# A change to a kernel

A Trainium2 kernel in raw Bass. Each change is traced through the code before it is run; then its result is given, and at the end why.

## The inputs

From the reference program:

~~~python
D_MODEL = 1024
BATCH = 1
SEQ = 1024
DEPTH = 2
DEC_BATCH = 8
DEC_SEQ = 1
PAST_LEN = 8192
PAGE_SIZE = 128
N_EVEN = (DEPTH + 1) // 2
N_ODD = DEPTH // 2
CHUNK = 64
EPS = 1e-6
NEG = -1e30
A_HEADS = 4
A_DK = 128
A_DV = 128
CONV_W = 4
A_QK = A_HEADS * A_DK
A_V = A_HEADS * A_DV
A_CONV_CH = 2 * A_QK + A_V
B_HEADS = 4
B_DK = 128
B_DV = 128
B_QK = B_HEADS * B_DK
B_V = B_HEADS * B_DV
ROPE_BASE = 10000.0
IN_A = A_CONV_CH + 2 * A_HEADS + A_V + 2 * B_QK + 2 * B_V
MIX_A = A_V + B_V
C_HEADS = 4
C_DK = 128
C_DV = 256
C_QK = C_HEADS * C_DK
C_V = C_HEADS * C_DV
IN_C = 2 * C_QK + 2 * C_V + 2 * C_HEADS
D_FF = 4 * D_MODEL
kernel_name = 'hybrid_gdn_retention_mlstm_step'
~~~

The reference program's inputs, by name, type and shape:

~~~text
x_prompt: float32 [1, 1024, 1024]
x_sample: float32 [8, 1, 1024]
state_conv_a: float32 [1, 8, 3, 1536]
state_delta_a: float32 [1, 8, 4, 128, 128]
state_ret_b: float32 [1, 8, 4, 128, 128]
state_mlstm_C: float32 [1, 8, 4, 128, 256]
state_mlstm_n: float32 [1, 8, 4, 128]
state_mlstm_m: float32 [1, 8, 4]
norm_mix_a: float32 [1, 1024]
w_in_a: float32 [1, 1024, 4104]
w_conv_a: float32 [1, 4, 1536]
a_log: float32 [1, 4]
dt_bias: float32 [1, 4]
gdn_gain: float32 [1, 128]
ret_gain: float32 [1, 128]
w_out_a: float32 [1, 1024, 1024]
norm_mix_c: float32 [1, 1024]
w_in_c: float32 [1, 1024, 3080]
b_gate_c: float32 [1, 8]
mlstm_gain: float32 [1, 256]
w_out_c: float32 [1, 1024, 1024]
norm_ffn: float32 [2, 1024]
w_up: float32 [2, 1024, 4096]
w_down: float32 [2, 4096, 1024]
final_gain: float32 [1024]
~~~

## The kernel

This version passes the check below. Parts that the changes do not touch are left out, as marked.

~~~python
from contextlib import ExitStack, contextmanager
import numpy as np
import concourse.bass as bass
from concourse import mybir
ALU = mybir.AluOpType
ACT = mybir.ActivationFunctionType
F32 = mybir.dt.float32
F32R = mybir.dt.float32r
P = 128
D_MODEL = 1024
SEQ = 1024
NB = 8
TOK = SEQ + NB
NT = 3
TT = TOK // NT
KC = D_MODEL // P
HEADS = 4
DK = 128
C = 128
# ... lines 20 to 23 left out
GROUPS = D_FF // D_MODEL
EPS = 1e-6
PAST_LEN = 8192
ROPE_BASE = 10000.0
# ... lines 28 to 45 stand in the diff
V_CONV = 48
V_M0 = V_CONV + 48
V_N0 = V_M0 + NB
V_HIST = V_N0 + HEADS * NB
V_ALL = V_HIST + 12 * 3 * NB
# ... lines 51 to 54 left out
class Tally:
    def __init__(self, eng, step):
        self.eng, self.step = eng, step
        self.n, self.names, self.last = {}, {}, None
        self.i, self.per = None, {}
# ... lines 60 to 64 left out
    def made(self, sem):
        key = sem.name
        self.n[key] = self.n.get(key, 0) + 1
        self.last = (sem, key)
        self.at = self._value(key)
        return sem, 1
    def stepped(self):
        return self.made(self.step)
    def settle(self):
        self.eng.wait_ge(self.last[0], self.at)
    def awaited(self, sem, by=1):
        key = "w " + sem.name
        self.n[key] = self.n.get(key, 0) + by
        return sem, self._value(key)
# ... lines 79 to 91 left out
def build(nc, io):
    with ExitStack() as ctx:
        def sem(name):
            return ctx.enter_context(nc.semaphore(name))
        base = (nc.sbuf_base + 31) // 32 * 32
        cursor = [base]
        def place(name, shape, dtype=F32, at=None):
            size = int(np.prod(shape[1:])) * 4
            if at is None:
                at = cursor[0]
                cursor[0] += (size + 31) // 32 * 32
            return nc.alloc_sbuf_tensor_at(name, list(shape), dtype, offset=at)
        R = TOK * 4
        raw = [place(f"w_raw{s}", [P, KC, P]) for s in range(2)]
        w_hi = [place(f"w_hi{s}", [P, KC, P], F32R) for s in range(2)]
        w_lo = [place(f"w_lo{s}", [P, KC, P], F32R) for s in range(2)]
        region = []
        ops = []
# ... lines 110 to 113 left out
        H = place("h", [P, KC, TOK])
        MIX = place("mix", [P, KC, TOK], at=h_at)
        extra = cursor[0]
        SSQ = place("ssq", [P, TOK])
        SQT = place("sq_third", [P, TOK])
        consts = place("consts", [P, K_ALL])
        vec = place("vec", [P, V_ALL])
# ... lines 121 to 123 left out
        convo = place("conv_out_rows", [P, 12, 3 + 3 * NB])
# ... lines 125 to 135 left out
        T_third = place("mlp_t", [P, TT], at=extra)
        U_third = place("mlp_u", [P, TT], at=extra + TT * 4)
        slots = []
        for layer in range(2):
# ... lines 140 to 145 stand in the diff
        rows_c = place("gate_rows_c", [P, TOK], at=h_at + 7 * R)
        ident, ones, causal = (consts[:, k:k + P] for k in (K_ID, K_ONE, K_CAUS))
        PJ = ctx.enter_context(nc.psum_tensor("proj", [P, NT, 512], F32))
        MB = [ctx.enter_context(nc.psum_tensor(f"bank{b}", [P, 512], F32)) for b in range(5)]
        w_loaded = [sem("w_loaded0"), sem("w_loaded1")]
# ... lines 151 to 156 stand in the diff
        state_in, state_final, stored = sem("state_in"), sem("state_final"), sem("stored")
        dve_step, act_step = sem("dve_step"), sem("act_step")
        setup_done = sem("setup_done")
        to_act, to_dve, to_pe = sem("to_act"), sem("to_dve"), sem("to_pe")
        act_to_pe = sem("act_to_pe")
        y_done = sem("y_done")
        full = {r: [sem(f"full_{r}{b}") for b in range(5)] for r in ("dve", "act")}
        drained = {r: [sem(f"drained_{r}{b}") for b in range(5)] for r in ("dve", "act")}
        def third(a, tt):
            return a[:, tt * TT:(tt + 1) * TT]
# ... lines 167 to 174 left out
        XR = {"mix0": 24, "xg1": 48, "hid0": 72, "xg2": 168, "mix1": 192, "xg3": 216, "hid1": 240}
        block = ctx.enter_context(nc.Block())
        @block.sync
        def _(sp):
# ... lines 179 to 185 left out
        def _(pool):
            def split(s, loads, done, free):
# ... lines 188 to 192 left out
                nc.gpsimd.tensor_tensor(w_lo[s][:], raw[s][:], w_hi[s][:].bitcast(F32),
                                        ALU.subtract).then_inc(w_split, 1)
# ... lines 195 to 201 left out
        def _(pe):
            n = Tally(pe, None)
            owner = [None] * 5
            def claim(b, reader):
                if owner[b]:
                    pe.wait_ge(drained[owner[b]][b], n.n["f" + owner[b] + str(b)])
                owner[b] = reader
            def publish(ins, b):
# ... lines 210 to 233 stand in the diff
                pe.wait_ge(ssq_added, 21 * (number + 1))
                for tt in range(NT):
                    claim(tt, "act")
                    publish(nc.tensor.matmul(MB[tt][:, 0:TT], ones, third(SSQ, tt), start=True, stop=True), tt)
            def over_partitions(lhs, src, reader):
# ... lines 239 to 241 left out
            def per_chunk(b, reader, half, f):
                claim(b, reader)
                for q in range(4):
                    last = f(MB[b][:, q * C:(q + 1) * C], 4 * half + q)
# ... lines 246 to 252 left out
            def sample_outer(values):
# ... lines 254 to 256 left out
                for j, v in enumerate(values):
                    last = nc.tensor.transpose(MB[4][0:NB, (j + 1) * P:(j + 2) * P], v, ident)
                publish(last, 4)
            def mixer_ab(s, h, delta):
# ... lines 261 to 341 left out
            def mixer_c(s, h):
# ... lines 343 to 363 left out
                for c in range(NC_):
# ... lines 365 to 374 left out
                    last = mm(MB[2][:, c:c + 1], chunk(QKW, c), ones[:, 0:1], False, True)
# ... lines 376 to 378 left out
                    for j, v in enumerate((chunk(V0, c), chunk(V1, c), ones[:, 0:1])):
                        last = mm(MB[3][:, j * P:j * P + v.shape[1]], chunk(Kd, c), v)
# ... lines 381 to 397 left out
                for j in range(2):
                    yield "outer"
                    pe.wait_ge(*n.awaited(to_pe))
                    for half in range(2):
                        claim(half, "dve")
                        publish(mm(MB[half][:], krow[0:NB, :], s[11][0:NB, half * 512:(half + 1) * 512]), half)
                yield "output"
                pe.wait_ge(*n.awaited(act_to_pe))
                for tt in range(NT):
# ... lines 407 to 416 stand in the diff
                for k in range(KC):
                    tile(t0 + 16 * g + k, (t0 + k) % 2, X)
                for k in range(KC):
                    tile(t0 + 16 * g + 8 + k, (t0 + k) % 2, Y, hid + 24 * g if k == 0 else None)
            def rows_turned(rows, count):
                pe.wait_ge(*n.awaited(to_pe))
                for half in range(2):
                    claim(half, "dve")
                    for q in range(4):
                        last = nc.tensor.transpose(MB[half][:, q * count:(q + 1) * count],
# ... lines 427 to 429 left out
            def projections(t0, count, X):
                for t in range(t0, t0 + count):
                    yield from tile_steps(t, t % 2, X)
            def weave(mixer, following, fill):
                for place in mixer:
                    for _ in range(fill[place]):
                        next(following, None)
                for _ in following:
                    pass
            XA, XB = ops
            pe.wait_ge(setup_done, 1)
            pe.wait_ge(consts_in, 32)
            tile(0, 0, XA, 0, first=True)
            norm_finish(0)
            for _ in projections(T_AB, 4, XA):
                pass
# ... lines 446 to 469 stand in the diff
            n = Tally(v, dve_step)
            tt_, ts_, stt = nc.vector.tensor_tensor, nc.vector.tensor_scalar, nc.vector.scalar_tensor_tensor
            def take(b):
                v.wait_ge(*n.awaited(full["dve"][b]))
                return MB[b]
            def done(b):
                return n.made(drained["dve"][b])
            def step(ins):
                ins.then_inc(*n.stepped())
                n.settle()
            def tell(sem):
                n.settle()
                v.sem_inc(*n.made(sem))
            def drain(t, tt, f):
                v.wait_ge(proj_full, 3 * t + tt + 1)
# ... lines 485 to 500 stand in the diff
            def project_steps(t, dst, scale=None):
                def f(ps, tt):
                    if scale is None:
                        return tt_(third(dst, tt), ps, third(rbc, tt), ALU.mult)
                    return stt(third(dst, tt), ps, scale, third(rbc, tt), ALU.mult, ALU.mult)
                for tt in range(NT):
                    drain(t, tt, f)
                    yield
            def projections(s, t0, u, count):
# ... lines 510 to 535 stand in the diff
                        step(nc.vector.tensor_copy(hi, m))
                        tt_(lo, m, hi.bitcast(F32), ALU.subtract).then_inc(x_ready, 1)
            def sample_outer(vm, j, pairs):
                step(tt_(cut(vm[0:NB, 0:NB * P], NB), rep(vrow[0:NB, j * P:(j + 1) * P], NB),
                         spread(consts[0:NB, K_ID:K_ID + NB], P), ALU.mult))
            def mixer_ab(s, h, delta, unit):
                def gate():
                    v.wait_ge(*n.awaited(to_dve))
                    step(stt(MIX[:, unit, :], s[16][:], 1.0, s[3][:], ALU.add, ALU.mult))
                def conv(x):
                    blk = x * HEADS + h
                    src, dst = s[x], s[4 + x]
# ... lines 548 to 561 left out
                if delta:
# ... lines 563 to 568 left out
                    for c in range(NC_):
                        last = ts_(chunk(s[11], c), chunk(s[7], c), gcol[:, c, h:h + 1], 0.0, ALU.subtract, ALU.min)
# ... lines 571 to 729 left out
            def mixer_c(s, h):
# ... lines 731 to 829 left out
                for half in range(2):
                    ps = take(2 + half)
                    for x in (12, 14):
                        o = chunk(s[x], 4 * half, 4)
                        last = tt_(o, o, ps[:], ALU.mult)
# ... lines 835 to 843 left out
            def mlp(t0, X, Y, number, gain, Xn):
                def up(t, c):
                    for tt in range(NT):
                        drain(t, tt, lambda ps, tt: tt_(T_third[:], ps, third(rbc, tt), ALU.mult))
                        v.wait_ge(proj_drained, 3 * t + tt + 1)
                        step(stt(U_third[:], T_third[:], 0.0, T_third[:], ALU.max, ALU.mult))
                        hi, lo = (y[:, c, tt * TT:(tt + 1) * TT] for y in Y)
                        step(nc.vector.tensor_copy(hi, U_third[:]))
                        tt_(lo, U_third[:], hi.bitcast(F32), ALU.subtract).then_inc(x_ready, 1)
                v.wait_ge(*n.awaited(rbc_ready))
                with n.loop(GROUPS - 1, {dve_step.name: 2 * NT * KC}) as g:
                    for c in range(KC):
                        up(t0 + 16 * g + c, c)
                    for c in range(KC):
                        for tt in range(NT):
                            hh = H[:, c, tt * TT:(tt + 1) * TT]
                            drain(t0 + 16 * g + 8 + c, tt, lambda ps, tt: tt_(hh, hh, ps, ALU.add))
                t1 = t0 + 16 * (GROUPS - 1)
                for c in range(KC):
# ... lines 863 to 869 stand in the diff
            v.wait_ge(consts_in, 32)
            for a, m in ((V_CONV, 48), (V_GDN, 4)):
                last = ts_(vec[:, a:a + m], vec[:, a:a + m], 0.5, None, ALU.mult)
            last.then_inc(setup_done, 1)
# ... lines 874 to 880 stand in the diff
            for tt in range(NT):
                v.wait_ge(proj_full, tt + 1)
                step(tt_(s[12][0:HEADS, tt * TT:(tt + 1) * TT], PJ[0:HEADS, tt, 0:TT], rbc[0:HEADS, tt * TT:(tt + 1) * TT], ALU.mult))
                tt_(rows_a[32:36, tt * TT:(tt + 1) * TT], PJ[32:36, tt, 0:TT],
                    rbc[32:36, tt * TT:(tt + 1) * TT], ALU.mult).then_inc(proj_drained, 1)
            v.wait_ge(proj_drained, NT)
            first = projections(s, T_AB, 0, 4)
            a = s[12][0:HEADS, :]
            ts_(a, a, vec[0:HEADS, V_DTB:V_DTB + 1], None, ALU.add).then_inc(*n.made(to_act))
# ... lines 890 to 898 left out
            ts_(rows_a[32:36, :], rows_a[32:36, :], 0.5, 0.5, ALU.mult, ALU.add).then_inc(*n.made(to_pe))
            for _ in first:
                pass
            for half in range(2):
                ps = take(half)
                nc.vector.tensor_copy(gcol[:, 4 * half:4 * half + 4, :], cut(ps[:, 0:4 * 36], 4)).then_inc(*done(half))
            n.settle()
            tell(to_act)
            v.wait_ge(*n.awaited(to_dve))
            step(stt(negbe[:], negbe[:], -1.0, gcol[:, :, 32:36], ALU.mult, ALU.mult))
            v.wait_ge(mask_in, 32)
# ... lines 910 to 920 stand in the diff
            v.wait_ge(h_spilled, 16 * KC)
            step(nc.vector.memset(rows_c[0:100, :], 0.0))
            I, F, B, Mr = (s[j][0:HEADS, :] for j in (12, 13, 14, 15))
            for tt in range(NT):
                v.wait_ge(proj_full, 3 * T_GC + tt + 1)
                step(tt_(I[:, tt * TT:(tt + 1) * TT], PJ[0:HEADS, tt, 0:TT], rbc[0:HEADS, tt * TT:(tt + 1) * TT], ALU.mult))
                tt_(F[:, tt * TT:(tt + 1) * TT], PJ[32:36, tt, 0:TT], rbc[32:36, tt * TT:(tt + 1) * TT],
                    ALU.mult).then_inc(proj_drained, 1)
            all_drained(T_GC)
            first = projections(s, T_C, 0, 6)
            step(ts_(I, I, vec[0:HEADS, V_BI:V_BI + 1], None, ALU.add))
            ts_(F, F, vec[0:HEADS, V_BF:V_BF + 1], None, ALU.add).then_inc(*n.made(to_act))
# ... lines 933 to 951 left out
            tt_(rows_c[96:100, :], I, B, ALU.subtract).then_inc(*n.made(to_pe))
# ... lines 953 to 956 left out
            for half in range(2):
                ps = take(half)
                nc.vector.tensor_copy(gcol[:, 4 * half:4 * half + 4, HEADS:2 * HEADS], cut(ps[:, 0:400], 4)[:, :, 64:68])
                nc.vector.tensor_copy(gcol[:, 4 * half:4 * half + 4, 0:HEADS],
                                      cut(ps[:, 0:400], 4)[:, :, 96:100]).then_inc(*done(half))
            tell(to_act)
            v.wait_ge(*n.awaited(to_dve))
            v.wait_ge(stored, n.awaited(stored, 48)[1])
# ... lines 965 to 975 stand in the diff
                stt(H[:, c, :], H[:, c, :], vcol(V_GAIN["final"] + c), rbc[:], ALU.mult, ALU.mult).then_inc(y_done, 1)
        @block.scalar
        def _(a):
# ... lines 979 to 981 left out
            def take(b):
                a.wait_ge(*n.awaited(full["act"][b]))
                return MB[b]
            def done(b):
                return n.made(drained["act"][b])
            def step(ins):
                ins.then_inc(*n.stepped())
                n.settle()
            def tell(sem):
                n.settle()
                a.sem_inc(*n.made(sem))
            def rsqrt_of_banks(dst, scale, sig):
                for tt in range(NT):
                    ps = take(tt)
# ... lines 996 to 1018 stand in the diff
                        ps = take(tt)
                        act(third(s[8], tt), ps[:, 0:TT], ACT.Copy).then_inc(*done(tt))
                act(s[16][:], s[3][:], ACT.Tanh, scale=0.5).then_inc(*n.made(to_dve))
                if delta:
                    a.wait_ge(*n.awaited(to_act))
                    act(s[10][:], s[4][:], ACT.Tanh).then_inc(*n.made(to_dve))
                    a.wait_ge(*n.awaited(to_act))
                    act(s[7][:], s[7][:], ACT.Exp)
                    act(s[11][:, 0:SEQ], s[11][:, 0:SEQ], ACT.Exp).then_inc(*n.made(to_dve))
                    a.wait_ge(*n.awaited(to_act))
                    act(s[10][:], s[4][:], ACT.Square).then_inc(*n.made(act_to_pe))
                    a.wait_ge(*n.awaited(to_act))
                    act(s[12][:], s[5][:], ACT.Tanh).then_inc(*n.made(to_dve))
                    a.wait_ge(*n.awaited(to_act))
                    act(s[12][:], s[5][:], ACT.Square).then_inc(*n.made(act_to_pe))
                    a.wait_ge(*n.awaited(to_act))
                    act(s[13][:], s[6][:], ACT.Tanh).then_inc(*n.made(to_dve))
                    nc.scalar.preload_act_table_set(LNEXP)
                    for sq in (10, 12):
                        rsqrt_of_banks(s[sq], 1.0, to_dve)
                    OT = s[6]
                else:
                    for x in range(2):
                        rot = s[(12, 14)[x]]
                        act(rot[0:64, :], s[x][64:128, :], ACT.Copy)
                        act(rot[64:128, :], s[x][0:64, :], ACT.Copy).then_inc(*n.made(to_dve))
                    OT = s[11]
                for c in range(NC_):
# ... lines 1047 to 1060 stand in the diff
                last.then_inc(*n.made(to_dve))
                a.wait_ge(*n.awaited(to_act))
                act(s[11][:, 0:SEQ], s[11][:, 0:SEQ], ACT.Exp)
                for j in (8, 10):
                    act(small[:, j * NB:(j + 1) * NB], small[:, j * NB:(j + 1) * NB], ACT.Exp)
                for tt in range(NT):
                    ps = take(tt)
                    act(third(s[6], tt), ps[:, 0:TT], ACT.Exp).then_inc(*done(tt))
                n.settle()
                tell(to_dve)
                for c in range(NC_):
                    for j, x in enumerate((12, 14)):
# ... lines 1073 to 1078 stand in the diff
                store(io["p_n"][h], S[:, 2 * P:2 * P + 1])
                store(io["s_n"][h], vec[:, V_N0 + h * NB:V_N0 + (h + 1) * NB])
                a.wait_ge(*n.awaited(to_act))
                act(s[10][:], s[12][:], ACT.Square)
                act(s[11][:], s[14][:], ACT.Square).then_inc(*n.made(act_to_pe))
                nc.scalar.preload_act_table_set(LNEXP)
                rsqrt_of_banks(s[10], 1.0 / (2 * P), to_dve)
            a.dma_start(consts[:], io["consts"]).then_inc(consts_in, 16)
            a.dma_start(vec[:], io["vec"]).then_inc(consts_in, 16)
            for c in range(KC):
# ... lines 1089 to 1098 stand in the diff
            a.wait_ge(mask_in, 16)
            a.dma_start(levels[:], io["levels"].rearrange("p (l m) -> p l m", l=LEVELS)).then_inc(mask_in, 16)
            s = slots[0]
            a.wait_ge(*n.awaited(to_act))
# ... lines 1103 to 1107 left out
            act(rows_a[32:36, :], rows_a[32:36, :], ACT.Tanh, scale=0.5).then_inc(*n.made(to_dve))
            a.wait_ge(*n.awaited(to_act))
            act(negbe[:], gcol[:, :, 0:HEADS], ACT.Exp).then_inc(*n.made(to_dve))
            for u in range(2 * HEADS):
                if u == HEADS:
                    a.wait_ge(proj_drained, 3 * (T_AB + 4 * u))
# ... lines 1114 to 1127 stand in the diff
            s = slots[1]
            a.dma_start(s[11][0:HEADS, :], io["scan_mask"]).then_inc(mask_in, 16)
            a.wait_ge(*n.awaited(to_act))
# ... lines 1131 to 1133 left out
            act(t, t, ACT.Ln, bias=eps[0:HEADS, 1:2]).then_inc(*n.made(to_dve))
            a.wait_ge(*n.awaited(to_act))
            store(io["p_m"], s[15][0:HEADS, SEQ - 1:SEQ])
            store(io["s_m"], s[15][0:HEADS, SEQ:TOK])
# ... lines 1138 to 1146 stand in the diff
                a.dma_start(io["y"][c], H[:, c, :]).then_inc(stored, 16)
            total = 16 * (2 * 2 * HEADS + 1 + 2 + 4 * HEADS + KC)
            a.wait_ge(stored, total)
            a.wait_ge(h_spilled, 16 * KC)
def shape_constants():
    f = np.float32
    i = np.arange(P)
    consts = np.zeros((P, K_ALL), f)
    consts[:, K_ID:K_ID + P] = np.eye(P)
# ... lines 1156 to 1182 left out
def kernel(x_prompt, x_sample, state_conv_a, state_delta_a, state_ret_b, state_mlstm_C, state_mlstm_n, state_mlstm_m,
# ... lines 1184 to 1187 left out
    def arr(a):
        return np.asarray(a)
    f = np.float32
    def tiles_of(w, rows, cols):
        w = arr(w)[rows:rows + D_MODEL]
        return [w[:, c:c + P].reshape(KC, P, P).transpose(1, 0, 2) for c in cols]
# ... lines 1194 to 1198 left out
    def mlp_tiles(layer):
        out = []
        for g in range(GROUPS):
# ... lines 1202 to 1219 stand in the diff
    for name, a in (("mix_a", arr(norm_mix_a)[0]), ("ffn0", arr(norm_ffn)[0]), ("mix_c", arr(norm_mix_c)[0]),
                    ("ffn1", arr(norm_ffn)[1]), ("final", arr(final_gain))):
        vec[:, V_GAIN[name]:V_GAIN[name] + KC] = a.reshape(KC, P).T
    vec[:, V_GDN] = arr(gdn_gain)[0]
# ... lines 1224 to 1245 left out
    io = {k: nc.dram_tensor(k, a.shape, F32, kind="ExternalInput").ap() for k, a in ins.items()}
    io.update({k: nc.dram_tensor(k, s, F32, kind="ExternalOutput").ap() for k, s in outs.items()})
    io["h_spill"] = nc.dram_tensor("h_spill", (KC, P, TOK), F32, kind="Internal").ap()
# ... lines 1249 to 1260 left out
    return tuple(np.ascontiguousarray(o) for o in out)
~~~

## The check

Each version is built for the chip and then run in the instruction-level simulator with its race detector on. The run must end, and the outputs must be finite and agree with the reference within bounds. A version can fail by a data race, a semaphore race, a deadlock, NaN or inf, wrong values, a read of memory that it has not written, or a refusal by the build. The simulator fills memory that was never written with NaN and refuses most reads of bytes that still belong to an earlier tile.

## Change 1, to the kernel above

~~~diff
--- before.py
+++ after.py
@@ -28,18 +28,24 @@
 QSCALE = DK ** -0.5
 T_AB = 1
 T_OUTA = T_AB + 2 * HEADS * 4
-T_MLP0 = T_OUTA + KC
+T_MLP0 = T_OUTA + KC + 1
 T_GC = T_MLP0 + GROUPS * 2 * KC
 T_C = T_GC + 1
 T_OUTC = T_C + HEADS * 6
-T_MLP1 = T_OUTC + KC
+T_MLP1 = T_OUTC + KC + 1
 TILES = T_MLP1 + GROUPS * 2 * KC
+KTAIL = (1, 2)
+PARTIAL = ((3, 0, 1, 2), (4, 5, 2, 3))
+ORDER = ((3, 4, 0, 5, 1, 6, 2, 7), (4, 0, 5, 6, 2, 1, 3, 7))
+IN_TURN = tuple(range(KC))
 DELTA_FILL = {"conv q": 20, "conv k": 16, "conv v": 14, "norm": 2, "operands": 8, "level": 0, "scan": 1,
               "state": 1, "residual": 1, "values": 0, "sample": 2, "rows": 2, "outer": 4, "output": 6}
 RETENTION_FILL = {"gate": 5, "rope q": 10, "rope k": 10, "operands": 8, "scan": 8,
                   "state": 4, "sample": 4, "rows": 5, "outer": 6, "output": 8}
 MLSTM_FILL = {"gate 0": 12, "gate 1": 8, "operands": 8, "scan": 10,
               "state": 6, "den": 4, "sample": 8, "rows": 8, "outer": 10, "output": 14}
+MLSTM_LAST_FILL = {"gate 0": 4, "gate 1": 4, "operands": 6, "scan": 6,
+                   "state": 3, "den": 3, "sample": 3, "rows": 4, "outer": 6, "output": 13}
 V_GAIN = {"mix_a": 0, "ffn0": 8, "mix_c": 16, "ffn1": 24, "final": 32}
 V_GDN, V_RET, V_ML = 40, 41, 42
 V_DTB, V_ALOG, V_BI, V_BF = 44, 45, 46, 47
@@ -140,6 +146,10 @@
             r0 = region[1 - layer]
             slots.append([place(f"s{layer}_{i}", [P, TOK], at=r0 + i * R) for i in range(16)]
                          + [place(f"s{layer}_{16 + i}", [P, TOK], at=extra + i * R) for i in range(2)])
+        tail_w = [(place("tail_hi0", [P, 4, P], F32R, at=region[1] + 15 * R),
+                   place("tail_lo0", [P, 4, P], F32R, at=region[1] + 15 * R + 4 * P * 4)),
+                  (place("tail_hi1", [P, 8, P], F32R, at=region[0] + 7 * R),
+                   place("tail_lo1", [P, 8, P], F32R, at=region[0] + 15 * R))]
         ss_c = place("sample_C", [P, NB, 2 * P], at=region[0] + 8 * R)
         levels = place("levels", [P, LEVELS, P], at=h_at + 6 * R)
         rows_a = place("gate_rows_a", [P, TOK], at=h_at + 7 * R)
@@ -151,6 +161,7 @@
         w_hi_done, w_split = sem("w_hi_done"), sem("w_split")
         proj_full, proj_drained = sem("proj_full"), sem("proj_drained")
         x_ready = sem("x_ready")
+        mix_hi, h_added = sem("mix_hi"), sem("h_added")
         sq_made, ssq_added, rbc_ready = sem("sq_made"), sem("ssq_added"), sem("rbc_ready")
         consts_in, h_in = sem("consts_in"), [sem(f"h_in{i}") for i in range(KC)]
         h_spilled, mask_in, bconst_in = sem("h_spilled"), sem("mask_in"), sem("bconst_in")
@@ -210,24 +221,24 @@
                 key = "f" + owner[b] + str(b)
                 n.n[key] = n.n.get(key, 0) + 1
                 ins.then_inc(full[owner[b]][b], 1)
-            def tile(t, slot, X, ready=None, first=False):
-                for _ in tile_steps(t, slot, X, ready, first):
+            def tile(t, slot, X, ready=None, first=False, order=IN_TURN):
+                for _ in tile_steps(t, slot, X, ready, first, order):
                     pass
-            def tile_steps(t, slot, X, ready=None, first=False):
+            def tile_steps(t, slot, X, ready=None, first=False, order=IN_TURN):
                 hi, lo = X
                 pe.wait_ge(w_split, t + 1)
                 for tt in range(NT):
                     if not first:
                         pe.wait_ge(proj_drained, 3 * t + tt - 2)
-                    for k in range(KC):
+                    for at, k in enumerate(order):
                         if ready is not None:
-                            pe.wait_ge(x_ready, ready + 3 * k + tt + 1)
+                            pe.wait_ge(x_ready, ready + 3 * at + tt + 1)
                         for j, (w, x) in enumerate(((w_hi, hi), (w_hi, lo), (w_lo, hi))):
                             last = nc.tensor.matmul(PJ[:, tt, 0:TT], w[slot][:, k, :],
                                                     x[:, k, tt * TT:(tt + 1) * TT],
-                                                    start=(k == 0 and j == 0),
-                                                    stop=(k == KC - 1 and j == 2))
-                        if k == KC - 1:
+                                                    start=(at == 0 and j == 0),
+                                                    stop=(at == len(order) - 1 and j == 2))
+                        if at == len(order) - 1:
                             last.then_inc(proj_full, 1)
                         yield
             def norm_finish(number):
@@ -407,10 +418,36 @@
                     claim(tt, "act")
                     mm(MB[tt][:, 0:TT], ones, third(s[10], tt), True, False)
                     publish(mm(MB[tt][:, 0:TT], ones, third(s[11], tt), False, True), tt)
-            def mlp(t0, X, Y, ready, hid):
+            def out_partial(layer, t0, X, ready):
+                pe.wait_ge(proj_drained, 3 * t0 + 3)
+                pe.sem_inc(proj_full, 3)
+                for j in range(4):
+                    t = t0 + 1 + j
+                    yield from tile_steps(t, t % 2, X, ready if j == 0 else None,
+                                          order=IN_TURN[:KC - KTAIL[layer]])
+            def out_rest(layer, t0, X, ready):
+                hi, lo = X
+                thi, tlo = tail_w[layer]
+                t, kt = t0 + 5, KTAIL[layer]
+                pe.wait_ge(x_ready, ready + 3 * KC)
+                for chunk_ in ORDER[layer]:
+                    if chunk_ not in PARTIAL[layer]:
+                        tile(t, t % 2, X)
+                        t += 1
+                        continue
+                    n0 = PARTIAL[layer].index(chunk_)
+                    for tt in range(NT):
+                        claim(tt, "dve")
+                        for k in range(kt):
+                            for j, (w, x) in enumerate(((thi, hi), (thi, lo), (tlo, hi))):
+                                last = nc.tensor.matmul(MB[tt][:, 0:TT], w[:, k * 4 + n0, :],
+                                                        x[:, KC - kt + k, tt * TT:(tt + 1) * TT],
+                                                        start=(k == 0 and j == 0), stop=(k == kt - 1 and j == 2))
+                        publish(last, tt)
+            def mlp(t0, X, Y, ready, hid, order):
                 with n.loop(GROUPS - 1, {}) as g:
                     for k in range(KC):
-                        tile(t0 + 16 * g + k, (t0 + k) % 2, X, ready if k == 0 else None)
+                        tile(t0 + 16 * g + k, (t0 + k) % 2, X, ready if k == 0 else None, order=order)
                     for k in range(KC):
                         tile(t0 + 16 * g + 8 + k, (t0 + k) % 2, Y, hid + 24 * g if k == 0 else None)
                 g = GROUPS - 1
@@ -446,24 +483,24 @@
             rows_turned(rows_a, 36)
             for u in range(2 * HEADS):
                 mixer = mixer_ab(slots[0], u % HEADS, u < HEADS)
-                following = projections(T_AB + 4 * u + 4, 4 if u < 2 * HEADS - 1 else 0, XA)
+                following = (projections(T_AB + 4 * u + 4, 4, XA) if u < 2 * HEADS - 1
+                             else out_partial(0, T_OUTA, XA, XR["mix0"]))
                 weave(mixer, following, DELTA_FILL if u < HEADS else RETENTION_FILL)
-            for k in range(KC):
-                tile(T_OUTA + k, (T_OUTA + k) % 2, XA, XR["mix0"] if k == 0 else None)
+            out_rest(0, T_OUTA, XA, XR["mix0"])
             norm_finish(1)
-            mlp(T_MLP0, XB, XA, XR["xg1"], XR["hid0"])
+            mlp(T_MLP0, XB, XA, XR["xg1"], XR["hid0"], ORDER[0])
             tile(T_GC, T_GC % 2, XB, XR["xg2"])
             norm_finish(2)
             for _ in projections(T_C, 6, XB):
                 pass
             rows_turned(rows_c, 100)
             for u in range(HEADS):
-                following = projections(T_C + 6 * u + 6, 6 if u < HEADS - 1 else 0, XB)
-                weave(mixer_c(slots[1], u), following, MLSTM_FILL)
-            for k in range(KC):
-                tile(T_OUTC + k, (T_OUTC + k) % 2, XB, XR["mix1"] if k == 0 else None)
+                following = (projections(T_C + 6 * u + 6, 6, XB) if u < HEADS - 1
+                             else out_partial(1, T_OUTC, XB, XR["mix1"]))
+                weave(mixer_c(slots[1], u), following, MLSTM_FILL if u < HEADS - 1 else MLSTM_LAST_FILL)
+            out_rest(1, T_OUTC, XB, XR["mix1"])
             norm_finish(3)
-            mlp(T_MLP1, XA, XB, XR["xg3"], XR["hid1"])
+            mlp(T_MLP1, XA, XB, XR["xg3"], XR["hid1"], ORDER[1])
             norm_finish(4)
         @block.vector
         def _(v):
@@ -485,16 +522,17 @@
                 f(PJ[:, tt, 0:TT], tt).then_inc(proj_drained, 1)
             def vcol(k):
                 return vec[:, k:k + 1]
-            def norm_chunk(c, tt, number, gain, X):
+            def norm_chunk(c, at, tt, number, gain, X, hi_by_act=False):
                 hh = H[:, c, tt * TT:(tt + 1) * TT]
                 if X is not None:
                     hi, lo = (x[:, c, tt * TT:(tt + 1) * TT] for x in X)
-                    step(ts_(hi, hh, vcol(gain + c), None, ALU.mult))
+                    if not hi_by_act:
+                        step(ts_(hi, hh, vcol(gain + c), None, ALU.mult))
                     stt(lo, hh, vcol(gain + c), hi.bitcast(F32), ALU.mult, ALU.subtract).then_inc(x_ready, 1)
                 v.wait_ge(*n.awaited(sq_made))
-                if c:
+                if at:
                     tt_(third(SSQ, tt), third(SSQ, tt), third(SQT, tt), ALU.add).then_inc(ssq_added, 1)
-                    v.wait_ge(ssq_added, 21 * number + 3 * (c - 1) + tt + 1)
+                    v.wait_ge(ssq_added, 21 * number + 3 * (at - 1) + tt + 1)
             def project(t, dst, scale=None):
                 for _ in project_steps(t, dst, scale):
                     pass
@@ -510,26 +548,59 @@
                 order = (3, 0, 1, 2) if count == 4 else (4, 5, 2, 3, 0, 1)
                 for j in range(count):
                     yield from project_steps(t0 + count * u + j, s[order[j]], QSCALE if (count, order[j]) == (6, 1) else None)
-            def weave(mixer, following, fill):
+            def weave(mixer, following, fill, per=KC):
                 steps = 0
                 for place in mixer:
-                    for _ in range((steps + fill[place]) // KC - steps // KC):
+                    for _ in range((steps + fill[place]) // per - steps // per):
                         next(following, None)
                     steps += fill[place]
                 for _ in following:
                     pass
             def all_drained(t):
                 v.wait_ge(proj_drained, 3 * t + 3)
-            def residual(t0, c, number, gain, X, reload=False, wait=True):
-                if reload:
-                    v.wait_ge(h_in[c], 16 * reload)
+            def residual(t, c, at, number, gain, X):
                 for tt in range(NT):
                     hh = H[:, c, tt * TT:(tt + 1) * TT]
-                    drain(t0 + c, tt, lambda ps, tt: tt_(hh, hh, ps, ALU.add))
-                    v.wait_ge(proj_drained, 3 * (t0 + c) + tt + 1)
-                    norm_chunk(c, tt, number, gain, X)
-            def mix_split(X, t_last):
-                for c in range(KC):
+                    drain(t, tt, lambda ps, tt: tt_(hh, hh, ps, ALU.add))
+                    v.wait_ge(proj_drained, 3 * t + tt + 1)
+                    norm_chunk(c, at, tt, number, gain, X)
+            def out_start(layer, t0, X):
+                for c in range(KC - KTAIL[layer]):
+                    v.wait_ge(*n.awaited(mix_hi))
+                    for tt in range(NT):
+                        hi, lo = (x[:, c, tt * TT:(tt + 1) * TT] for x in X)
+                        tt_(lo, MIX[:, c, tt * TT:(tt + 1) * TT], hi.bitcast(F32), ALU.subtract).then_inc(x_ready, 1)
+                    if c == 0:
+                        v.wait_ge(w_split, t0 + 1)
+                        m = 4 * KTAIL[layer]
+                        for dst, src in zip(tail_w[layer], (w_hi, w_lo)):
+                            last = nc.vector.tensor_copy(dst[:], src[t0 % 2][:, 0:m, :].bitcast(F32))
+                        step(last)
+                        v.sem_inc(proj_drained, 3)
+            def out_partial(s, layer, t0):
+                for j in range(4):
+                    dst = s[PARTIAL[layer][j]]
+                    for tt in range(NT):
+                        drain(t0 + 1 + j, tt, lambda ps, tt: nc.vector.tensor_copy(third(dst, tt), ps))
+                        yield
+            def out_rest(s, layer, t0, number, gain, X, loads):
+                t = t0 + 5
+                for at, c in enumerate(ORDER[layer]):
+                    v.wait_ge(h_in[c], 16 * loads)
+                    if c not in PARTIAL[layer]:
+                        residual(t, c, at, number, gain, X)
+                        t += 1
+                        continue
+                    for tt in range(NT):
+                        ps = take(tt)
+                        hh, part = H[:, c, tt * TT:(tt + 1) * TT], third(s[c], tt)
+                        tt_(part, part, ps[:, 0:TT], ALU.add).then_inc(*done(tt))
+                        n.settle()
+                        tt_(hh, hh, part, ALU.add).then_inc(*n.made(h_added))
+                        n.settle()
+                        norm_chunk(c, at, tt, number, gain, X)
+            def mix_split(X, layer):
+                for c in range(KC - KTAIL[layer], KC):
                     for tt in range(NT):
                         hi, lo = (x[:, c, tt * TT:(tt + 1) * TT] for x in X)
                         m = MIX[:, c, tt * TT:(tt + 1) * TT]
@@ -863,7 +934,7 @@
                     up(t1 + c, c)
                 v.wait_ge(x_ready, XR["hid0" if number == 2 else "hid1"] + 24 * GROUPS)
                 for c in range(KC):
-                    residual(t1 + 8, c, number, gain, Xn)
+                    residual(t1 + 8 + c, c, c, number, gain, Xn)
             XA, XB = ops
             nc.vector.memset(eps[:, 0:1], EPS)
             nc.vector.memset(eps[:, 1:2], 1.0)
@@ -874,7 +945,7 @@
             for c in range(KC):
                 v.wait_ge(h_in[c], 16)
                 for tt in range(NT):
-                    norm_chunk(c, tt, 0, V_GAIN["mix_a"], XA)
+                    norm_chunk(c, c, tt, 0, V_GAIN["mix_a"], XA, hi_by_act=True)
             s = slots[0]
             step(nc.vector.memset(rows_a[0:36, :], 0.0))
             v.wait_ge(*n.awaited(rbc_ready))
@@ -910,11 +981,14 @@
             for u in range(2 * HEADS):
                 all_drained(T_AB + 4 * u + 3)
                 tell(to_act)
-                following = projections(s, T_AB, u + 1, 4) if u < 2 * HEADS - 1 else iter(())
-                weave(mixer_ab(s, u % HEADS, u < HEADS, u), following, DELTA_FILL if u < HEADS else RETENTION_FILL)
-            mix_split(XA, T_OUTA - 1)
-            for c in range(KC):
-                residual(T_OUTA, c, 1, V_GAIN["ffn0"], XB, reload=2)
+                mixer = mixer_ab(s, u % HEADS, u < HEADS, u)
+                if u < 2 * HEADS - 1:
+                    weave(mixer, projections(s, T_AB, u + 1, 4), DELTA_FILL if u < HEADS else RETENTION_FILL)
+                else:
+                    out_start(0, T_OUTA, XA)
+                    weave(mixer, out_partial(s, 0, T_OUTA), RETENTION_FILL, KC - KTAIL[0])
+            mix_split(XA, 0)
+            out_rest(s, 0, T_OUTA, 1, V_GAIN["ffn0"], XB, 2)
             mlp(T_MLP0, XB, XA, 2, V_GAIN["mix_c"], XB)
             s = slots[1]
             v.wait_ge(*n.awaited(rbc_ready))
@@ -965,11 +1039,13 @@
             for u in range(HEADS):
                 all_drained(T_C + 6 * u + 5)
                 tell(to_act)
-                following = projections(s, T_C, u + 1, 6) if u < HEADS - 1 else iter(())
-                weave(mixer_c(s, u), following, MLSTM_FILL)
-            mix_split(XB, T_OUTC - 1)
-            for c in range(KC):
-                residual(T_OUTC, c, 3, V_GAIN["ffn1"], XA, reload=3)
+                if u < HEADS - 1:
+                    weave(mixer_c(s, u), projections(s, T_C, u + 1, 6), MLSTM_FILL)
+                else:
+                    out_start(1, T_OUTC, XB)
+                    weave(mixer_c(s, u), out_partial(s, 1, T_OUTC), MLSTM_LAST_FILL, KC - KTAIL[1])
+            mix_split(XB, 1)
+            out_rest(s, 1, T_OUTC, 3, V_GAIN["ffn1"], XA, 3)
             mlp(T_MLP1, XA, XB, 4, V_GAIN["final"], None)
             v.wait_ge(*n.awaited(rbc_ready))
             for c in range(KC):
@@ -996,23 +1072,38 @@
                     act(third(dst, tt), ps[:, 0:TT], ACT.Ln, bias=eps[:, 0:1], scale=scale).then_inc(*done(tt))
                 n.settle()
                 act(dst[:], dst[:], ACT.Exp, scale=-0.5).then_inc(*n.made(sig))
-            def squares(c, tt, number):
+            def squares(c, at, tt, number):
                 hh = H[:, c, tt * TT:(tt + 1) * TT]
-                if c >= 2:
-                    a.wait_ge(ssq_added, 21 * number + 3 * (c - 2) + tt + 1)
-                act(third(SQT if c else SSQ, tt), hh, ACT.Square).then_inc(sq_made, 1)
-            def norm_of(t0, number, after=None):
-                for c in range(KC):
+                if at >= 2:
+                    a.wait_ge(ssq_added, 21 * number + 3 * (at - 2) + tt + 1)
+                act(third(SQT if at else SSQ, tt), hh, ACT.Square).then_inc(sq_made, 1)
+            def norm_of(t0, number, after=None, layer=None):
+                t = t0
+                for at, c in enumerate(IN_TURN if layer is None else ORDER[layer]):
+                    partial = layer is not None and c in PARTIAL[layer]
                     for tt in range(NT):
-                        a.wait_ge(proj_drained, 3 * (t0 + c) + tt + 1)
-                        squares(c, tt, number)
+                        if partial:
+                            a.wait_ge(*n.awaited(h_added))
+                        else:
+                            a.wait_ge(proj_drained, 3 * t + tt + 1)
+                        squares(c, at, tt, number)
+                    t += not partial
                     if after:
                         after(c)
                 rsqrt_of_banks(rbc, 1.0 / D_MODEL, rbc_ready)
             def store(dst, src):
                 a.dma_start(dst, src).then_inc(stored, 16)
-            def mixer_ab(s, h, delta):
+            def mix_high(layer, X):
+                for c in range(KC - KTAIL[layer]):
+                    act(X[0][:, c, :], MIX[:, c, :], ACT.Copy).then_inc(mix_hi, 1)
+            def reload(src, base, chunks):
+                for c in chunks:
+                    a.wait_ge(x_ready, base + 3 * c + 3)
+                    a.dma_start(H[:, c, :], src[c]).then_inc(h_in[c], 16)
+            def mixer_ab(s, h, delta, start=None, midway=None):
                 a.wait_ge(*n.awaited(to_act))
+                if start:
+                    start()
                 a.dma_start(s[9][:, 0:NB * P], io["state_a" if delta else "state_b"][h]).then_inc(state_in, 16)
                 if delta:
                     for tt in range(NT):
@@ -1047,14 +1138,18 @@
                     ps = take(2)
                     act(chunk(OT, c), ps[:, 0:C], ACT.Copy).then_inc(*done(2))
                 n.settle()
+                if midway:
+                    midway()
                 a.wait_ge(*n.awaited(to_act))
                 store(io["s_state_a" if delta else "s_state_b"][h], s[9][:, 0:NB * P])
                 store(io["p_state_a" if delta else "p_state_b"][h], S[:, 0:P])
                 act(s[12][:], OT[:], ACT.Square).then_inc(*n.made(act_to_pe))
                 nc.scalar.preload_act_table_set(LNEXP)
                 rsqrt_of_banks(s[12], 1.0 / DK, to_dve)
-            def mixer_c(s, h):
+            def mixer_c(s, h, start=None, midway=None):
                 a.wait_ge(*n.awaited(to_act))
+                if start:
+                    start()
                 a.dma_start(ss_c[:], io["state_c"][h].rearrange("p (b v) -> p b v", b=NB)).then_inc(state_in, 16)
                 for j in range(2):
                     last = act(s[16 + j][:], s[4 + j][:], ACT.Tanh, scale=0.5)
@@ -1073,6 +1168,8 @@
                         ps = take(j)
                         act(chunk(s[x], c), ps[:, 0:C], ACT.Copy).then_inc(*done(j))
                 tell(to_dve)
+                if midway:
+                    midway()
                 a.wait_ge(*n.awaited(to_act))
                 store(io["s_state_c"][h].rearrange("p (b v) -> p b v", b=NB), ss_c[:])
                 store(io["p_state_c"][h], S[:, 0:2 * P])
@@ -1089,10 +1186,13 @@
                 a.dma_start(H[:, c, :], io["x"][c]).then_inc(h_in[c], 16)
             a.dma_start(slots[0][11][0:HEADS, :], io["scan_mask"]).then_inc(mask_in, 16)
             a.wait_ge(setup_done, 1)
+            XH = ops[0][0]
             for c in range(KC):
                 a.wait_ge(h_in[c], 16)
                 for tt in range(NT):
-                    squares(c, tt, 0)
+                    act(XH[:, c, tt * TT:(tt + 1) * TT], H[:, c, tt * TT:(tt + 1) * TT], ACT.Copy,
+                        scale=vec[:, V_GAIN["mix_a"] + c:V_GAIN["mix_a"] + c + 1])
+                    squares(c, c, tt, 0)
             nc.scalar.preload_act_table_set(LNEXP)
             rsqrt_of_banks(rbc, 1.0 / D_MODEL, rbc_ready)
             a.wait_ge(x_ready, 24)
@@ -1114,14 +1214,14 @@
                     a.dma_start(s[4][:], io["cos"]).then_inc(bconst_in, 16)
                     a.dma_start(s[5][:], io["sin"]).then_inc(bconst_in, 16)
                     a.dma_start(s[8][:, 0:8 * P], io["retention"]).then_inc(bconst_in, 16)
-                mixer_ab(s, u % HEADS, u < HEADS)
-            def reload(src, base):
-                for c in range(KC):
-                    a.wait_ge(x_ready, base + 3 * c + 3)
-                    a.dma_start(H[:, c, :], src[c]).then_inc(h_in[c], 16)
-            reload(io["x"], XR["mix0"])
+                if u < 2 * HEADS - 1:
+                    mixer_ab(s, u % HEADS, u < HEADS)
+                else:
+                    mixer_ab(s, u % HEADS, False, lambda: mix_high(0, ops[0]),
+                             lambda: reload(io["x"], XR["mix0"], [c for c in ORDER[0] if c < KC - KTAIL[0]]))
             store(io["conv_rows"], convo[:].rearrange("p a b -> p (a b)"))
-            norm_of(T_OUTA, 1)
+            reload(io["x"], XR["mix0"], range(KC - KTAIL[0], KC))
+            norm_of(T_OUTA + 5, 1, layer=0)
             def spill(c):
                 a.dma_start(io["h_spill"][c], H[:, c, :]).then_inc(h_spilled, 16)
             norm_of(T_MLP0 + 16 * (GROUPS - 1) + 8, 2, spill)
@@ -1138,9 +1238,13 @@
             a.wait_ge(*n.awaited(to_act))
             act(gcol[:, :, HEADS:2 * HEADS], gcol[:, :, HEADS:2 * HEADS], ACT.Exp).then_inc(*n.made(to_dve))
             for u in range(HEADS):
-                mixer_c(s, u)
-            reload(io["h_spill"], XR["mix1"])
-            norm_of(T_OUTC, 3)
+                if u < HEADS - 1:
+                    mixer_c(s, u)
+                else:
+                    mixer_c(s, u, lambda: mix_high(1, ops[1]),
+                            lambda: reload(io["h_spill"], XR["mix1"], [c for c in ORDER[1] if c < KC - KTAIL[1]]))
+            reload(io["h_spill"], XR["mix1"], range(KC - KTAIL[1], KC))
+            norm_of(T_OUTC + 5, 3, layer=1)
             norm_of(T_MLP1 + 16 * (GROUPS - 1) + 8, 4)
             for c in range(KC):
                 a.wait_ge(y_done, c + 1)
@@ -1202,18 +1306,26 @@
             out += tiles_of(w_up[layer], 0, range(g * D_MODEL, (g + 1) * D_MODEL, P))
             out += tiles_of(w_down[layer], g * D_MODEL, range(0, D_MODEL, P))
         return out
+    def out_tiles(w, layer):
+        tail = np.zeros((P, KC, P), f)
+        for k in range(KTAIL[layer]):
+            for j, c in enumerate(PARTIAL[layer]):
+                r = (KC - KTAIL[layer] + k) * P
+                tail[:, 4 * k + j] = w[r:r + P, c * P:(c + 1) * P]
+        full = [c for c in ORDER[layer] if c not in PARTIAL[layer]]
+        return [tail] + tiles_of(w, 0, [c * P for c in (*PARTIAL[layer], *full)])
     wa, wc = arr(w_in_a)[0], arr(w_in_c)[0]
     tiles = [gate_tile(wa, 1536, 1540)]
     for h in range(HEADS):
         tiles += tiles_of(wa, 0, [1544 + h * P, h * P, 512 + h * P, 1024 + h * P])
     for h in range(HEADS):
         tiles += tiles_of(wa, 0, [3592 + h * P, 2056 + h * P, 2568 + h * P, 3080 + h * P])
-    tiles += tiles_of(arr(w_out_a)[0], 0, range(0, D_MODEL, P)) + mlp_tiles(0)
+    tiles += out_tiles(arr(w_out_a)[0], 0) + mlp_tiles(0)
     tiles += [gate_tile(wc, 3072, 3076)]
     for h in range(HEADS):
         tiles += tiles_of(wc, 0, [2048 + 2 * h * P, 2048 + (2 * h + 1) * P, 1024 + 2 * h * P, 1024 + (2 * h + 1) * P,
                                   h * P, 512 + h * P])
-    tiles += tiles_of(arr(w_out_c)[0], 0, range(0, D_MODEL, P)) + mlp_tiles(1)
+    tiles += out_tiles(arr(w_out_c)[0], 1) + mlp_tiles(1)
     assert len(tiles) == TILES
     w_all = np.stack(tiles).reshape(TILES, P, KC * P)
     vec = np.zeros((P, V_ALL), f)
~~~

### Trace

1. Hunks in order.
- Constants: T_MLP0 and T_MLP1 gain one tile each; KTAIL, PARTIAL, ORDER, IN_TURN and MLSTM_LAST_FILL appear.
- Memory: tail_w aliases slots[0][15], slots[1][7] and slots[1][15].
- Semaphores: mix_hi and h_added.
- PE: tile_steps takes an order; out_partial and out_rest (banks MB[0..2]) are new; mlp takes an order.
- PE main: the last mixer of each layer is woven with out_partial.
- Vector: norm_chunk gains `at` and `hi_by_act`; weave gains `per`; residual is reworked; out_start, out_partial, out_rest and a shorter mix_split are new.
- Vector main: the first norm passes `hi_by_act=True`.
- ACT: squares and norm_of take positions; mix_high, reload, start and midway are added; the opening loop writes XH.
- Host: out_tiles builds a tail tile plus eight others.

2. Tile numbering. With GROUPS = 4, T_OUTA = 33 and T_MLP0 = 42. Tile 33 is the tail, 34 to 37 the partials (t0+1+j), and 38 to 41 the full ones (t = t0+5 onward). The host emits `[tail] + tiles_of(...)` over PARTIAL and then the non-partial chunks of ORDER, which is nine. T_GC = 106, T_C = 107, T_OUTC = 131, T_MLP1 = 140, TILES = 204. TILES is even, as 202 was. The indices agree on both sides.

3. Does the tail tile keep the slot protocol? Before the last layer-0 mixer Vector waits on proj_drained at 3*32+3 = 99. out_start waits for w_split 34, copies 4 (or 8) blocks, settles, and adds 3, giving 102. PE waits for `3 * t0 + 3` = 102 and only then adds 3 to proj_full. All 99 earlier proj_full increments must be complete for Vector to have reached 99. Neither semaphore has two unordered incrementers here. The pool's free condition is in lines left out, so it is not judged.

4. Do the tail bytes fit? tail_hi0 and tail_lo0 take 2048 B each, 4096 in total, against R = 4128. Each layer-1 piece is 4096 B in one slot. Whether a mixer touches s[15] or s[7] in the last unit is in left-out lines. XB's lo chunk 7 lands on slots[0][15], but it is last in ORDER[0], after chunk 2's tail matmuls have been taken. For layer 1, XA's hi chunk 7 lands on slots[1][7] and its lo chunk 7 on slots[1][15], again last.

5. Partial sums: s[c] holds chunk c's partial, and XB hi chunk c has the same bytes. out_rest adds the bank into `part`, settles, adds into H, settles, and only then norm_chunk overwrites that third. This is ordered on Vector by its own semaphore waits.

6. Could the last mixer's weave deadlock? PE places `fill` steps at 7 per third and Vector drains `(steps + fill) // 7` thirds. PE's wait for third T needs third T-3 drained, which Vector has done by the same place. out_start needs mix_hi from ACT, which runs `start()` right after the same to_act that Vector tells beforehand. Its x_ready increments are 21, from 24 to 45; PE's greatest wait in out_partial is 24+18+3 = 45. mix_split brings it to 48, as `ready + 3 * KC` asks. No cycle appears in the printed lines.

7. H aliases MIX. Does reload overwrite MIX too early? Reload of chunk c waits for `base + 3 * c + 3`, which comes after Vector's lo for that chunk, itself after mix_hi for it. Chunk 3 waits for 36. Chunk 7 (and chunk 6 in layer 1) waits for the later mix_split. The reuse is ordered.

8. Banks in out_rest: claim(tt, "dve") waits for the previous owner's drain, and Vector's take and done pair one to one. norm_finish then claims for ACT behind those drains. h_added is awaited once per third by ACT. The mlp's `order=ORDER[...]` matches the sequence in which x_ready is raised.

9. Now the first norm. ACT runs, for each c and tt:
`act(XH[:, c, ...], H[...], ACT.Copy, scale=vec[...])`, with no then_inc, followed by `squares(c, c, tt, 0)`, whose Square carries `.then_inc(sq_made, 1)`. A [P, 1] scale pointer is something the Trainium skill's ScalarE page allows. Both gains are in vec, behind setup_done.

10. Which wait orders Vector's read of XH? norm_chunk with hi_by_act skips the `step(ts_(hi, ...))` and goes directly to
`stt(lo, hh, vcol(gain + c), hi.bitcast(F32), ALU.mult, ALU.subtract).then_inc(x_ready, 1)`.
Only after it comes `v.wait_ge(*n.awaited(sq_made))`. First trip, c = 0, tt = 0: Vector has waited for consts_in and `h_in[0]` at 16. Both are met by DMA completions, not by ACT's compute. It has itself raised setup_done, which ACT waits for before its first Copy. So Vector's read of XH[:, 0, 0:344] has no edge from ACT's write.

11. Do later trips differ? At (0, 1) Vector has seen sq_made = 1, which covers ACT's Copy for (0, 0) only; the Copy for (0, 1) is issued after that increment. A middle trip, (3, 1), is the 11th piece: sq_made has been awaited up to 10. The last, (7, 2), has been awaited to 23 and needs 24. ssq_added is raised by Vector itself and supplies no edge. Every one of the 24 pieces is read one wait too early. The Trainium skill's overview states that engines are independent processors synchronised only through semaphores, so nothing implicit helps.

12. What values would result? XH has not been written before this, so a Vector read that wins the timing takes NaN into lo; x_ready then also releases PE onto hi. That is the value-side symptom of the same missing edge. The missing edge itself exists on every schedule, and a race detector sees the unordered write and read pair at the first chunk.

13. Weighing. The tail tile, partial sums, reload and counts hold in the printed lines, with mixer use of s[15] and s[7] unseen. The unordered XH access between ACT and Vector comes near the kernel's start, before any of those. The forecast is a data race on the XA hi operand, ahead of a NaN or unwritten-read report.

Verdict before the run: it fails with a data race (chance of passing: 3 in 100).

### Result

The version read memory that it had not written, or went out of bounds.

~~~text
RuntimeError: Attempt to read data for sbuf tensor x_hi0_55 (id: 12) accessed memory that's uninitialized
~~~

## Trying a fix

Steps 10 and 11 found it: `x_hi0_55` (id 12) is the hi half of XA, read by the `stt` before its `sq_made` wait. The uninitialized read of step 12 came first. The repair must await `sq_made` before that read, exactly once per piece.

~~~diff
--- before.py
+++ after.py
@@ -527,8 +527,11 @@
                 if X is not None:
                     hi, lo = (x[:, c, tt * TT:(tt + 1) * TT] for x in X)
-                    if not hi_by_act:
+                    if hi_by_act:
+                        v.wait_ge(*n.awaited(sq_made))
+                    else:
                         step(ts_(hi, hh, vcol(gain + c), None, ALU.mult))
                     stt(lo, hh, vcol(gain + c), hi.bitcast(F32), ALU.mult, ALU.subtract).then_inc(x_ready, 1)
-                v.wait_ge(*n.awaited(sq_made))
+                if not hi_by_act:
+                    v.wait_ge(*n.awaited(sq_made))
                 if at:
                     tt_(third(SSQ, tt), third(SSQ, tt), third(SQT, tt), ALU.add).then_inc(ssq_added, 1)
~~~

Each Square follows its Copy in ScalarE's strict FIFO, so its `sq_made` increment covers both, and `x_ready` then covers hi and lo for PE. The tally still counts 24 waits. ACT at chunk c needs only `ssq_added` of chunk c - 1, raised earlier, so no cycle forms. The remaining risk is a fault hidden behind this one, most likely the aliasing of `s[7]` and `s[15]` in left-out mixer lines; passing is likelier than not. Chance of passing: 80 in 100.

The patched version failed with a semaphore race.

~~~text
SemaphoreRace: DVE (I-16768) waits for semaphore $126 stored >= 256, which can be met by Activation (I-20588) (incremented it to 240), Activation (I-20589) (incremented it to 256) and also by Activation (I-20589) (incremented it to 256), Activation (I-20600) (incremented it to 272): on hardware the wait may pass after either.
~~~

### A second try, on top of the first

The first fault is gone; a second one that it hid now shows. Each `mixer_ab` makes two stores of 16, so eight units bring `stored` to 256, the count DVE awaits, likely in the last unit's left-out lines. The increments to 240 and 256 are then that unit's state stores, and I-20600, to 272, is `conv_rows`. The change put this store before the final reload. Only the midway reload now precedes it, with `x_ready` at most 45 from `out_start`, so the store may finish before the last state store. Formerly all of `reload` came first, up to `x_ready` 48. A repair can order the store after DVE's wait. The tail reload awaits 48, which `mix_split` raises after the mixer. Layer 1 has no store between its reloads and `y_done`.

~~~diff
--- before.py
+++ after.py
@@ -1223,6 +1223,6 @@
                     mixer_ab(s, u % HEADS, False, lambda: mix_high(0, ops[0]),
                              lambda: reload(io["x"], XR["mix0"], [c for c in ORDER[0] if c < KC - KTAIL[0]]))
+            reload(io["x"], XR["mix0"], range(KC - KTAIL[0], KC))
             store(io["conv_rows"], convo[:].rearrange("p a b -> p (a b)"))
-            reload(io["x"], XR["mix0"], range(KC - KTAIL[0], KC))
             norm_of(T_OUTA + 5, 1, layer=0)
             def spill(c):
~~~

The tail reload's wait for `x_ready` 48 now stands between DVE's wait for 256 and the store, and an increment ordered after a wait is safe. The total stays: 272 after this store, 304 after `p_m` and `s_m`, as DVE's later wait by 48 expects. `x_ready` 48, which the store now stands behind, does not itself wait for that store, so no new cycle arises. Layer 1 has likely not been reached yet; the use of `s[7]` and `s[15]` in left-out mixer lines remains the main risk. Chance of passing: 83 in 100.

The patched version passed the check.

The pass bears out both causes. The first hunk ran alone and left the second fault; the second hunk was not run without the first, and the patch was not run on a chip. It cures both faults, giving up the `lo` work before each Square and the `conv_rows` store ahead of the tail reload. The place of DVE's wait was a guess at left-out lines. "Layer 1 has no store between its reloads and `y_done`" holds only from the tail reload on: `mixer_c` makes four between `midway()` and the tail reload.

## Why change 1 failed

The deciding rule for the first fault is the one that step 11 takes from the overview page: engines are ordered only by semaphores. In the passing kernel Vector wrote hi itself, and `step` waited for that write. ScalarE's FIFO order lets the Square's increment stand for the Copy as well.

A chip could be harmed too: where Vector's read comes first, lo would be computed from stale hi, and `x_ready` could release TensorE early. Not run.

The second fault has its own rule. Where a wait counts DMA increments, as here, an increment that the wait did not count is safe only when it is ordered after the wait or after the increments that the wait counted. Two stores issued one after the other need not finish in that order, so issue order on ScalarE gave neither. Before the change the full `reload` supplied the first kind of order: its last wait followed Vector's `mix_split`, and so the end of the last mixer.

The trace in hindsight. Steps 9 to 11 found the first fault, and their counts hold: piece (3, 1) is the 11th with 10 awaited, and (7, 2) the 24th with 23.

Step 13 went wrong: "The forecast is a data race on the XA hi operand, ahead of a NaN or unwritten-read report". It assumed without checking that the race report precedes the read check. Step 12 had already noted that XH "has not been written before this", and the stated check lists a read of unwritten memory as a failure of its own. The printed gates favour Vector: ScalarE's Copy needs `setup_done` as well as `h_in[0]`, and Vector had passed its own `setup_done` increment. A read of unwritten memory was therefore the better forecast.

Step 12's "takes NaN into lo" is also off for this checker, which stopped at the read instead of carrying the NaN on.

The trace missed the second fault. Step 7 checked the split `reload` only for its overwriting of MIX, and no step counted `stored` or asked what the full reload had done for the `conv_rows` store behind it. Step 13's "reload and counts hold" was too wide. The patched version keeps the split and moves that store behind the tail reload.

To carry over. When a producer moves to another engine, check that the consumer's wait stands before its read. If the buffer's first write is the moved one, an unwritten-read report may come before a race report, where the read runs first. When a block of waits is split or moved, check which later increments of a shared semaphore it had been holding back.
